# A change to a kernel

A Trainium2 kernel in raw Bass. Each change is traced through the code before it is run; then its result is given, and at the end why.

## The inputs

From the reference program:

~~~python
D_MODEL = 1024
BATCH = 1
SEQ = 1024
DEPTH = 1
ML_WIDTH = D_MODEL // 2
ML_HEADS = 4
ML_HEAD_DIM = ML_WIDTH // ML_HEADS
ML_CHUNK = 128
G_WIDTH = D_MODEL // 4
G_HEADS = 4
G_HEAD_DIM = G_WIDTH // G_HEADS
G_CHUNK = 128
C_WIDTH = D_MODEL // 4
C_GROUPS = 4
CONV_WIDTH = 31
MIX_WIDTH = ML_WIDTH + G_WIDTH + C_WIDTH
P_IN = 4 * ML_WIDTH + 2 * ML_HEADS + 2 * G_WIDTH + 2 * C_WIDTH
N_EXPERTS = 16
N_GROUPS = 4
EXPERTS_PER_GROUP = N_EXPERTS // N_GROUPS
TOP_K = 2
D_EXPERT = D_MODEL // 2
DEEPNORM_ALPHA = (2.0 * DEPTH) ** 0.25
DEEPNORM_BETA = (8.0 * DEPTH) ** -0.25
LN_EPS = 1e-5
kernel_name = "hybrid_mlstm_gmlp_conv_groupmoe_deepnorm"
~~~

The reference program's inputs, by name, type and shape:

~~~text
x: float32 [1, 1024, 1024]
w_in: float32 [1, 1024, 3080]
b_in: float32 [1, 3080]
mlstm_norm_w: float32 [1, 512]
gmlp_norm_w: float32 [1, 256]
gmlp_norm_b: float32 [1, 256]
gmlp_ws: float32 [1, 4, 128, 128]
gmlp_bs: float32 [1, 4, 128]
conv_w: float32 [1, 31, 256]
conv_b: float32 [1, 256]
conv_norm_w: float32 [1, 256]
conv_norm_b: float32 [1, 256]
w_out: float32 [1, 1024, 1024]
ln1_w: float32 [1, 1024]
ln1_b: float32 [1, 1024]
router_w: float32 [1024, 16]
router_b: float32 [16]
w_gate: float32 [1, 16, 1024, 512]
w_up: float32 [1, 16, 1024, 512]
w_down: float32 [1, 16, 512, 1024]
ln2_w: float32 [1, 1024]
ln2_b: float32 [1, 1024]
~~~

## The kernel

This version passes the check below. Parts that the changes do not touch are left out, as marked.

~~~python
from contextlib import ExitStack
import concourse.bass as bass
import numpy as np
from concourse import mybir
F32 = mybir.dt.float32
F32R = mybir.dt.float32r
I32 = mybir.dt.int32
BF16 = mybir.dt.bfloat16
ALU = mybir.AluOpType
AF = mybir.ActivationFunctionType
AX = mybir.AxisListType
P = 128
D = 1024
SEQ = 1024
KC = D // P
T = SEQ // P
# ... lines 17 to 46 left out
PASSES = ((0, 0), (1, 0), (0, 1))
PRIMED = 1
class Chunk:
    def __init__(self, c, n, r):
        self.c, self.n, self.r, self.b = c, n, r, n % 2
    def plus(self, d):
        n = self.n + d
        return Chunk(self.c + d, n, self.r + (n // 2 - self.n // 2))
def chunk_steps(eng, step, own=None):
# ... lines 56 to 80 left out
    def link(self, ins):
        self.eng.wait_ge(self.sem, self.done(ins))
# ... lines 83 to 87 left out
def hybrid_kernel(nc, x, w_in, b_in, mlstm_norm_w, gmlp_norm_w, gmlp_norm_b, gmlp_ws, gmlp_bs,
# ... lines 89 to 91 left out
    with ctx:
# ... lines 93 to 111 left out
        x1_dram = dram("x1_scratch", (SEQ, D))
        y_dram = dram("y_scratch", ((TILES_MAX + 1) * P, D))
# ... lines 114 to 122 left out
        arena = sb("arena", [P, 12352 + 2048])
# ... lines 124 to 131 left out
        def at(phase, *shape):
            n = int(np.prod(shape))
            o = used[phase]
            used[phase] = o + n
            assert used[phase] <= NF, (phase, used[phase])
            v = work[:, o:o + n]
            if len(shape) == 2:
                v = v.rearrange("p (a b) -> p a b", a=shape[0])
            elif len(shape) == 3:
                v = v.rearrange("p (a b c) -> p a b c", a=shape[0], b=shape[1])
            return v
# ... lines 143 to 190 left out
        tok = sb("token_index", [P, 32], I32)
# ... lines 192 to 213 left out
        hb0 = at("b", GW)
        nmask = at("b", P)
        used["b"] = 4 * 512
        og0 = at("b", HEADS, DH)
        ha = at("b", HEADS, DH)
        C = at("b", HEADS, DH + 1)
        rw = at("b", KC, NE)
        used["b"] = 5 * 512 + MLW + 2 * GW + HEADS * P
        ln1 = at("b", 2, D)
        kin = [at("b", HEADS, DH), halves(spare[:, 0:MLW])]
        qin = [at("b", HEADS, P), halves(spare[:, MLW:2 * MLW])]
        nm = [at("b", HEADS, P), halves(spare[:, 2 * MLW:3 * MLW])]
        vau = [at("b", HEADS, DH + 1), halves(spare[:, 2304:2304 + HEADS * (DH + 1)])]
        og = [og0, halves(spare[:, 3 * MLW:4 * MLW])]
        hbin = [hb0, spare[:, 4 * MLW:4 * MLW + GW]]
        xin = [rows[:, 0], rows[:, 3]]
        x1s, x1T = rows[:, 1], rows[:, 2]
        rt = work[:, 0:5 * T * NE].rearrange("p (i t e) -> p i t e", i=5, t=T)
        used["c"] = 5 * T * NE
        whole = arena[:, 12352:14400].bitcast(BF16)
        hot_lo = whole[:, 0:2 * T * P].rearrange("p (i n) -> p i n", n=P)
        hot_hi = whole[:, 2 * T * P:2 * T * (P + 64)].rearrange("p (i n) -> p i n", n=64)
        disp = whole[:, 2 * T * (P + 64):2 * T * (P + 64) + T * NE].rearrange("p (t e) -> p t e", t=T)
        ones_bf = whole[:, 2 * T * (P + 64) + T * NE:2 * T * (P + 64) + T * NE + P]
        stri = whole[:, 2 * T * (P + 64) + T * NE + P:2 * T * (P + 64) + T * NE + 2 * P]
        pairs = at("c", T * NG, 6)
        gsc = at("c", T, NG)
        gsel = at("c", T, NG)
        mx = at("c", T)
        cnt = at("c", 5, NE)
        more_than = at("c", NE, T - 1)
        partf = at("c", 2, 2, T)
        hot_tile = at("c", 2 * T, 32)
# ... lines 247 to 255 stand in the diff
        psum = ctx.enter_context(nc.psum_tensor("banks", [P, 8, 512], F32))
        def bank(i):
            return psum[:, i, :]
        def by_rows(v):
            return v.partition_broadcast(P)
        bias_loads = [(b_tm[:, i, 0:w], by_rows(b_in[0, c:c + w])) for i, (c, w) in
                       enumerate(((C_GATE, 2 * HEADS + GW), (C_GV, GW), (C_K, MLW), (C_V, MLW), (C_O, MLW)))]
        first_bias, small_loads = bias_loads[0], bias_loads[1:]
        small_loads += [(wsl, gmlp_ws[0].rearrange("h t s -> t h s")),
                        (mlw, by_rows(mlstm_norm_w[0])), (gnw[:, 0, :], by_rows(gmlp_norm_w[0])), (gnw[:, 1, :], by_rows(gmlp_norm_b[0])),
                        (packed[0:TAPS, :], conv_w[0, :, 0:P]), (packed[TAPS:2 * TAPS, :], conv_w[0, :, P:CW]),
                        (packed[68:72, :], gmlp_bs[0]),
                        (packed[72:76, :], b_in[0, C_Q:C_Q + MLW].rearrange("(f p) -> f p", p=P)),
                        (packed[76:80, :], b_in[0, C_CA:C_CA + 2 * CW].rearrange("(f p) -> f p", p=P)),
                        (rb, by_rows(router_b))]
        small_loads += [(packed[62 + 2 * i:64 + 2 * i, :], v[0].rearrange("(f p) -> f p", p=P)) for i, v in enumerate((conv_b, conv_norm_w, conv_norm_b))]
        SMALL_LOADS = len(small_loads)
        st_full = [sem(f"stage{i}_loaded") for i in range(UNITS)]
        small_in, bias_in = sem("small_loaded"), sem("first_bias_loaded")
        made = sem("constants_made")
        xt_ready, xt_hi, xt_lo = sem("x_transposed"), sem("x_hi"), sem("x_lo")
        w_hi, w_lo, w_free = sem("weights_hi"), sem("weights_lo"), sem("weights_used")
        proj_done, proj_read = sem("projected"), sem("projection_read")
        act_done = sem("projection_activated")
        og_ready = sem("output_gate_ready")
        ev_out = [sem(f"spill{i}_stored") for i in range(4)]
        dve_own, act_own = sem("dve_own"), sem("act_own")
        ws_ready, ws_read = sem("ws_transposed"), sem("ws_copied")
        gv_stats, gv_rstd, z_ready, z_mixed, hb_ready, hb_out = (
            sem(n) for n in ("gv_stats", "gv_rstd", "z_ready", "z_mixed", "hb_ready", "hb_stored"))
        g_ln, g_logf, g_sums, g_u, g_uT, g_cm, g_back, g_m, g_bc, g_w, g_we, g_wk, g_nmT, g_nm, nm_out = (
            sem(n) for n in ("gate_log", "logf_ready", "gate_sums", "gate_u", "gate_u_transposed",
                             "cummax_ready", "cummax_back", "m_ready", "m_broadcast", "gate_args", "gate_weights",
                             "state_weights", "negM_transposed", "negM_rows", "negM_stored"))
        cv_sum, cv_mid, cv_sq, cv_var, cv_rstd, cv_norm, cv_done = (
# ... lines 291 to 307 left out
        rt_exp, dispatch_ready, rank_ps, hot_ready, tok_ps, tok_ready = (
# ... lines 309 to 349 left out
        def each_tile(eng, regs, body, own=None):
            g_reg, low, high = (eng.alloc_register(f"{regs}_{n}") for n in ("tile", "counts", "later_counts"))
            eng.reg_mov(g_reg, 0)
            for i, reg in enumerate((low, high)):
# ... lines 354 to 379 left out
        def sp_experts(sp):
# ... lines 381 to 387 left out
            sp.wait_ge(tok_ready, 1)
# ... lines 389 to 415 left out
        def final(t, i):
            n = 3 * (t % SETS) + i
            return arena[:, n * D:(n + 1) * D] if n < 14 else last_rows
        def pool_experts(pool, own):
            def gather(j, first=False):
                if not first:
                    pool.wait_ge(xe_in, 16 * j)
                pool.tensor_copy(tok1, tok[:, bass.ds(j, 1)]).then_inc(idx_ready, 1)
# ... lines 424 to 429 left out
                pool.indirect_dma_start(out=xe, out_offset=None, in_=x1_dram,
                                        in_offset=bass.IndirectOffsetOnAxis(ap=tok1, axis=0)).then_inc(xe_in, 16)
            pool.wait_ge(x1_out, PRIMED + 16 * T)
            pool.wait_ge(tok_ready, 1)
# ... lines 434 to 437 left out
            for i, src in enumerate((ln2_w[0], ln2_b[0])):
# ... lines 439 to 450 left out
            for t in range(T):
# ... lines 452 to 454 left out
                pool.tensor_tensor(final(t, 0), final(t, 0), ln2[:, 1, :], ALU.add).then_inc(out_ready, 1)
        def pe_experts(pe):
# ... lines 457 to 468 left out
            last.then_inc(tok_ps, 1)
            def transpose_rows(j):
                pe.wait_ge(xe_in, j * 16 + 16)
                for k in range(KC):
                    last = pe.transpose(psum[:, 4 + k // 4, (k % 4) * P:(k % 4 + 1) * P], xe[:, k:D:KC], ident[:, :])
# ... lines 474 to 479 left out
            def body(e, g, last_tile, more):
                pe.wait_ge(xe_lo, g + 1)
                for k in range(KC):
                    if k % 2 == 0:
                        pe.wait_ge(xw_lo, e * UNITS + k // 2 + 1)
                    for i, (hx, hw) in enumerate(PASSES):
                        last = pe.matmul(bank(0), XR[:, hx, k, :], wg[:, hw, k, :], start=(k == 0 and i == 0), stop=(k == KC - 1 and i == 2))
# ... lines 487 to 489 left out
                for a in range(2):
                    for k in range(KC):
# ... lines 492 to 495 left out
                        for i, (hx, hw) in enumerate(PASSES):
                            last = pe.matmul(bank(up_bank[a])[:, 0:DH2], XR[:, hx, k, :], wu[:, hw, k, a * DH2:(a + 1) * DH2],
# ... lines 498 to 504 left out
                for f in range(FC):
# ... lines 506 to 508 left out
                    for i, (hx, hw) in enumerate(PASSES):
                        for half in range(2):
                            last = pe.matmul(bank(2 + half), HR[:, hx, f, :], wd[:, hw, f, half * 512:half * 512 + 512],
# ... lines 512 to 570 left out
        def dve_experts(dve, own):
# ... lines 572 to 581 left out
            own.link(dve.tensor_scalar(rtv(0), rtv(0), 1.0, None, ALU.add))
            own.link(dve.reciprocal(rtv(0), rtv(0)))
            own.link(dve.tensor_tensor(rtv(1), rtv(0), rb.unsqueeze(1).to_broadcast([P, T, NE]), ALU.add))
            v = grp(rtv(1))
            dve.tensor_tensor(pairs[:, :, 0:3], v[:, :, 0:3], v[:, :, 1:4], ALU.add)
            dve.tensor_tensor(pairs[:, :, 3:5], v[:, :, 0:2], v[:, :, 2:4], ALU.add)
            own.link(dve.tensor_tensor(pairs[:, :, 5:6], v[:, :, 0:1], v[:, :, 3:4], ALU.add))
            own.link(dve.tensor_reduce(gsc.rearrange("p t g -> p (t g)"), pairs, AX.X, ALU.max))
            def first_max(dst, src, desc, n):
                own.link(dve.tensor_reduce(mx, src, AX.X, ALU.max))
                own.link(dve.tensor_tensor(dst, src, over(mx, n), ALU.is_equal))
                own.link(dve.tensor_tensor(dst, dst, desc.unsqueeze(1).to_broadcast([P, T, n]), ALU.mult))
# ... lines 594 to 597 left out
            own.link(dve.tensor_tensor(grp(rtv(2)), grp(rtv(1)), gflat.unsqueeze(2).to_broadcast([P, T * NG, EG]), ALU.mult))
            own.link(dve.tensor_scalar(gsel, gsel, 1.0, -NEG, ALU.subtract, ALU.mult))
            own.link(dve.tensor_tensor(grp(rtv(2)), grp(rtv(2)), gflat.unsqueeze(2).to_broadcast([P, T * NG, EG]), ALU.add))
            first_max(rtv(3), rtv(2), i_desc, NE)
            own.link(dve.scalar_tensor_tensor(rtv(2), rtv(3), -3.0e38, rtv(2), ALU.mult, ALU.add))
            first_max(rtv(4), rtv(2), i_desc, NE)
            dve.tensor_tensor(disp, rtv(3), rtv(4), ALU.add).then_inc(dispatch_ready, 1)
            dve.wait_ge(rank_ps, 1)
            own.link(dve.tensor_copy(cnt[:, 0, :], bank(1)[:, 0:NE]))
            own.link(dve.tensor_tensor(more_than, cnt[:, 0:1, :].rearrange("p a e -> p (a e)").unsqueeze(2).to_broadcast([P, NE, T - 1]),
                                       i_thr.unsqueeze(1).to_broadcast([P, NE, T - 1]), ALU.is_gt))
            own.link(dve.tensor_reduce(cnt[:, 1, :], more_than, AX.X, ALU.add))
            own.link(dve.tensor_tensor(packing, cnt[0:1, 1, :].rearrange("p (a e) -> p a e", a=2), place[0:1].unsqueeze(1).to_broadcast([1, 2, NE // 2]), ALU.mult))
            own.link(dve.tensor_reduce(packed_sum, packing, AX.X, ALU.add))
            dve.tensor_copy(ntiles[0:1, 0:2], packed_sum)
            own.link(dve.tensor_scalar(cnt[:, 2, :], cnt[:, 1, :], 1.0, float(P), ALU.add, ALU.mult))
            dve.memset(cnt[:, 4, :], 0.0)
            own.link(dve.memset(hot_lo[:, 0, :], 0.0))
            own.link(dve.tensor_tensor_scan(cnt[:, 3, :], cnt[:, 2, :], cnt[:, 4, :], 0.0, ALU.add, ALU.add))
            dve.tensor_scalar(ntiles[0:1, 2:3], cnt[0:1, 3, NE - 1:NE], 1.0 / P, None, ALU.mult)
            own.link(dve.tensor_tensor(cnt[:, 4, :], cnt[:, 3, :], cnt[:, 2, :], ALU.subtract))
            own.link(dve.tensor_tensor(rtv(1), bank(0)[:, 0:T * NE].rearrange("p (t e) -> p t e", t=T),
                                       cnt[:, 4:5, :].to_broadcast([P, T, NE]), ALU.add))
            for i in range(2):
                own.link(dve.tensor_tensor(rtv(2), rtv(3 + i), rtv(1), ALU.mult))
                own.link(dve.tensor_reduce(slot[:, i, :], rtv(2), AX.X, ALU.add))
            own.link(dve.tensor_copy(sloti[:, :, :], slot))
            own.link(dve.tensor_scalar(parts[:, 0], sloti[:, :, :], P - 1, None, ALU.bitwise_and))
            own.link(dve.tensor_scalar(parts[:, 1], sloti[:, :, :], 7, None, ALU.logical_shift_right))
            own.link(dve.tensor_copy(partf, parts[:, :, :, :]))
            dve.tensor_tensor(hot_lo, i_lo.unsqueeze(1).to_broadcast([P, 2 * T, P]),
                              partf[:, 0].rearrange("p a t -> p (a t)").unsqueeze(2).to_broadcast([P, 2 * T, P]), ALU.is_equal)
            own.link(dve.tensor_tensor(hot_tile, i_lo[:, 0:32].unsqueeze(1).to_broadcast([P, 2 * T, 32]),
                                       partf[:, 1].rearrange("p a t -> p (a t)").unsqueeze(2).to_broadcast([P, 2 * T, 32]), ALU.is_equal))
            dve.tensor_scalar(hot_hi[:, :, 0:32], hot_tile, i_tok[:, 0:1], None, ALU.mult)
# ... lines 633 to 647 stand in the diff
            def rows_lo(j):
                dve.wait_ge(xe_hi, j + 1)
                dve.tensor_tensor(XR[:, 1], psum[:, 4:6, :].rearrange("p a (k n) -> p (a k) n", n=P), XR[:, 0].bitcast(F32),
                                  ALU.subtract).then_inc(xe_lo, 1)
            for u in range(6):
                split_lo(0, u)
            rows_lo(0)
            for u in range(6, UNITS):
                split_lo(0, u)
            def hidden(g, a):
                half = slice(a * DH2, (a + 1) * DH2)
                dve.wait_ge(up_ps, 2 * g + a + 1)
                dve.wait_ge(sil_sb, g + 1)
                dve.tensor_tensor(hid[:, half], sil[:, half], bank(up_bank[a])[:, 0:DH2], ALU.mult).then_inc(hid_sb, 1)
            def hidden_lo(g, a):
                dve.wait_ge(hr_hi, 2 * g + a + 1)
                dve.tensor_tensor(HR[:, 1, 2 * a:2 * a + 2], bank(hidT_bank[a])[:, 0:DH2].rearrange("p (f n) -> p f n", f=2),
                                  HR[:, 0, 2 * a:2 * a + 2].bitcast(F32), ALU.subtract).then_inc(hr_lo, 1)
            def body(e, g, last_tile, more):
                def split(*units):
                    if last_tile and more:
                        for u in units:
                            split_lo(e + 1, u)
                split(0)
                hidden(g, 0)
                split(1, 2)
                hidden_lo(g, 0)
                hidden(g, 1)
                split(3)
                hidden_lo(g, 1)
                rows_lo(g + 1)
                split(4, 5, 6, 7, 8, 9, 10, 11)
            each_tile(dve, "dve", body, own)
            def gated(t, i):
                xr = final(t, 2)
                return dve.scalar_tensor_tensor(xr, final(t, i), gatew[:, i, t:t + 1], xr, ALU.mult, ALU.add)
            for t in range(T + 1):
# ... lines 685 to 688 left out
                if t > 0:
# ... lines 690 to 692 left out
                    dve.scalar_tensor_tensor(shift_f[:, t - 1:t], mv_f[:, t - 1, 0:1], -1.0, r, ALU.mult, ALU.mult).then_inc(fin_rstd, 1)
# ... lines 694 to 702 left out
                if t > 0:
                    dve.wait_ge(fin_norm, t)
                    dve.tensor_tensor(final(t - 1, 0), final(t - 1, 1), ln2[:, 0, :], ALU.mult).then_inc(scaled_ready, 1)
        @block.sync
        def _(sp):
# ... lines 708 to 711 left out
            for c0, width in GROUPS:
                for u in range(4):
                    if 4 <= n < 12:
                        sp.wait_ge(xt_ready, n % 8 + 1)
                    elif n >= 12:
                        sp.wait_ge(w_lo, n - 8 + 1)
# ... lines 718 to 723 left out
            for k in range(KC):
                sp.wait_ge(w_lo, n - 8 + 1)
# ... lines 726 to 744 left out
            def step(ch):
                ahead = ch.plus(2)
# ... lines 747 to 751 left out
                if ch.n >= 2:
                    store_x1(ch.plus(-2))
# ... lines 754 to 768 left out
            sp.wait_ge(w_lo, 28 + 4)
# ... lines 770 to 773 left out
            for i, v in enumerate((ln1_w, ln1_b)):
# ... lines 775 to 779 left out
        def _(pool):
# ... lines 781 to 789 left out
            for i in range(NE // 2):
                pool.memset(place[:, i:i + 1], float(T ** i))
# ... lines 792 to 801 left out
            def mask(ch):
                v = nm[ch.b]
                pool.wait_ge(nm_in[ch.b], 16 * ch.r + 16)
                pool.tensor_tensor(v, v, nmask.unsqueeze(1).to_broadcast([P, HEADS, P]), ALU.add).then_inc(nm_masked, 1)
            def weigh_v(ch):
# ... lines 807 to 810 left out
                pool.tensor_tensor(vw, vau[b], w4[:, 0, bass.ds(ch.c * HEADS, HEADS)].unsqueeze(2).to_broadcast([P, HEADS, DH + 1]),
                                   ALU.mult).then_inc(vw_sb, 1)
# ... lines 813 to 834 left out
                    pool.wait_ge(hb_ready, 4)
                    pool.dma_start(hb_dram.rearrange("(t p) n -> p t n", p=P), ug).then_inc(hb_out, 16)
                    own.link(pool.memset(nmask, 0.0))
                    own.link(pool.affine_select(out=nmask, in_=nmask, compare_op=ALU.is_ge, fill=NEG, base=0,
                                                pattern=[[1, P]], channel_multiplier=-1))
                    pool.wait_ge(hb_out, 16)
                    pool.memset(vau[0][:, :, DH:DH + 1], 1.0).then_inc(ones_col, 1)
            def step(ch):
                if ch.n < T - 1:
                    weigh_v(ch.plus(1))
                if ch.n < T - 2:
                    mask(ch.plus(2))
            mask(Chunk(1, 1, 0))
            pool.wait_ge(w_lo, 28 + 4)
            pool.memset(vau[1][:, :, DH:DH + 1], 1.0).then_inc(ones_col, 1)
            pool.wait_ge(ones_col, 2)
            chunk_steps(pool, step)
            pool_experts(pool, own)
        @block.tensor
        def _(pe):
            pe.wait_ge(made, 2)
            def transpose_x(t):
                pe.wait_ge(st_full[t], 16)
                if t >= 2:
                    pe.wait_ge(xt_lo, t - 1)
                b = 4 + 2 * (t % 2)
                for k in range(KC):
                    last = pe.transpose(psum[:, b + k // 4, (k % 4) * P:(k % 4 + 1) * P], stage[:, t, k:D:KC], ident[:, :])
                last.then_inc(xt_ready, 1)
            def group(g, width, features, turn=0, first=False, jobs=range(JOBS)):
                for j in jobs:
                    if not (first and j < 4):
                        pe.wait_ge(proj_read, g * JOBS + j - 3)
                    b = bank(j % 4)
# ... lines 869 to 875 stand in the diff
                                                 start=(k == 0 and i == 0), stop=(k == KC - 1 and i == 2))
                            else:
                                last = pe.matmul(b[:, 0:width], xT[:, hx, k, j * P:(j + 1) * P], wc[:, hw, k, 0:width],
                                                 start=(k == 0 and i == 0), stop=(k == KC - 1 and i == 2))
                        if j == JOBS - 1 and k % 2 == 1 and k < KC - 1:
                            last.then_inc(w_free, 1)
                    last.then_inc(proj_done, 1)
            transpose_x(0)
            for j in range(JOBS):
                if j + 1 < T:
                    transpose_x(j + 1)
                pe.wait_ge(xt_lo, j + 1)
                group(0, GROUPS[0][1], False, first=True, jobs=[j])
            pe.wait_ge(made, 3)
            for h in range(HEADS):
                pe.transpose(bank(4)[:, h * P:(h + 1) * P], wsl[:, h, :], ident[:, :])
            pe.wait_ge(small_in, 16 * SMALL_LOADS)
            pe.transpose(bank(5)[:, 0:80], packed, ident[0:80, 0:80]).then_inc(ws_ready, 1)
            group(1, GROUPS[1][1], False)
            pe.wait_ge(g_logf, 1)
            pe.matmul(bank(5)[:, 0:NC_], tri[:, :], gt[:, 2, :], start=True, stop=True)
            pe.matmul(bank(5)[:, NC_:2 * NC_], ones[:, :], gt[:, 2, :], start=True, stop=True).then_inc(g_sums, 1)
            group(2, GROUPS[2][1], True, turn=2)
            pe.wait_ge(g_u, 1)
            pe.transpose(bank(5)[0:NC_, 128:256], uS, ident[:, :])
            pe.transpose(bank(5)[0:NC_, 256:384], gt[:, 6, :], ident[:, :]).then_inc(g_uT, 1)
            group(3, GROUPS[3][1], True)
            pe.wait_ge(g_cm, 1)
            pe.transpose(bank(5)[:, 384:384 + NC_], gT[0:NC_, 0, :], ident[0:NC_, 0:NC_])
            pe.transpose(bank(5)[0:1, 448:448 + NC_], gT[0:NC_, 1, 0:1], ident[0:NC_, 0:NC_]).then_inc(g_back, 1)
            pe.wait_ge(z_ready, 1)
            pe.wait_ge(ws_read, 1)
            for h in range(HEADS - 1):
                pe.matmul(bank((4, 6, 7)[h]), wsT[:, h, :], gvs[:, :, h * GHD:(h + 1) * GHD], start=True, stop=True).then_inc(z_mixed, 1)
# ... lines 910 to 918 left out
            def channel_sums(src, signal):
                for half in range(2):
                    for f in range(2):
                        last = pe.matmul(bank(6 + half), ones[:, :], src[:, f, half * 512:half * 512 + 512], start=(f == 0), stop=(f == 1))
# ... lines 923 to 939 left out
                pe.wait_ge(kq_in[ch.b], 32 * ch.r + 32)
                pe.wait_ge(kT_sb, ch.c + 1)
                for h in range(HEADS):
                    last = pe.matmul(bank(1)[:, h * P:(h + 1) * P], kT[:, h, :], qin[ch.b][:, h, :], start=True, stop=True)
                last.then_inc(st_ps, 1)
            def numerators(ch):
                c, b = ch.c, ch.b
                pe.wait_ge(v_in[b], 16 * ch.r + 16)
                pe.wait_ge(ones_col, 1 if ch.n == 0 else 2)
                pe.wait_ge(pt_sb, c + 1)
                pe.wait_ge(c_sb, c + 1)
                if ch.n >= 3:
                    pe.wait_ge(lg_read, PRIMED + c - 2)
                elif ch.n >= 1:
                    pe.wait_ge(num_sb, c)
                    pe.wait_ge(lg_read, PRIMED + c - 2)
                for h in range(HEADS):
                    o = (h % 2) * (DH + 1)
                    pe.matmul(psum[:, 4 + h // 2, o:o + DH + 1], qin[b][:, h, :], C[:, h, :], start=True, stop=True)
                for h in range(HEADS):
                    o = (h % 2) * (DH + 1)
                    last = pe.matmul(psum[:, 2 + h // 2, o:o + DH + 1], nm[b][:, h, :], vau[b][:, h, :], start=True, stop=True)
                last.then_inc(ii_ps, 1)
            def state_products(ch):
                pe.wait_ge(vw_sb, ch.c + 1)
                pe.wait_ge(inter_sb, ch.c + 1)
                for h in range(HEADS):
                    o = (h % 2) * (DH + 1)
                    last = pe.matmul(psum[:, 4 + h // 2, o:o + DH + 1], kin[ch.b][:, h, :], vw[:, h, :], start=True, stop=True)
                last.then_inc(state_ps, 1)
            def out_projection(ch, half, ks):
                if half == 0:
                    pe.wait_ge(xr_lo, ch.c + 1)
# ... lines 973 to 979 stand in the diff
                    last.then_inc(y_half, 1)
            def transpose_x1(ch):
                pe.wait_ge(ln1_in, 48)
                pe.wait_ge(x1_ready, ch.c + 1)
                if ch.n < T - 2:
                    pe.wait_ge(num_sb, ch.c + 3)
                else:
                    pe.wait_ge(num_sb, T)
                    pe.wait_ge(lg_read, PRIMED + ch.c)
                for k in range(KC):
                    last = pe.transpose(psum[:, 2 + k // 4, (k % 4) * P:(k % 4 + 1) * P], x1s[:, k:D:KC], ident[:, :])
                last.then_inc(x1T_ps, 1)
            def route(ch):
                pe.wait_ge(x1T_sb, ch.c + 1)
                for k in range(KC):
                    last = pe.matmul(bank(2)[:, 0:NE], x1T[:, k * P:(k + 1) * P], rw[:, k, :], start=(k == 0), stop=(k == KC - 1))
                last.then_inc(lg_ps, 1)
            def transpose_h(ch):
                pe.wait_ge(ha_ready, ch.c + 1)
                pe.wait_ge(og_hb_in[ch.b], 32 * ch.r + 32)
                if ch.n < T - 1:
                    pe.wait_ge(kT_sb, ch.c + 2)
                    pe.wait_ge(pt_sb, ch.c + 2)
                for h in range(HEADS):
                    pe.transpose(bank(0)[:, h * P:(h + 1) * P], ha[:, h, :], ident[:, :])
                for k in range(2):
                    last = pe.transpose(bank(1)[:, k * P:(k + 1) * P], hbin[ch.b][:, k * P:(k + 1) * P], ident[:, :])
                last.then_inc(hT_ps, 1)
            def step(ch):
                n = ch.n
                mixes, projects, routes = n < T, 1 <= n <= T, n >= 2
# ... lines 1011 to 1018 stand in the diff
                if n < T - 1:
                    transpose_k(ch.plus(1))
                if projects:
                    out_projection(ch.plus(-1), 1, range(KC // 2))
                if n < T - 1:
                    scores(ch.plus(1))
                if routes:
                    transpose_x1(ch.plus(-2))
                if mixes:
                    transpose_h(ch)
                if projects:
                    out_projection(ch.plus(-1), 1, range(KC // 2, KC))
                if routes:
                    route(ch.plus(-2))
            pe.wait_ge(proj_read, 7 * JOBS)
            transpose_k(Chunk(0, 0, 0))
            scores(Chunk(0, 0, 0))
            chunk_steps(pe, step)
            pe_experts(pe)
        @block.scalar
        def _(act):
            own = Links(act, act_own, "act_links")
            def x_hi(t):
                act.wait_ge(xt_ready, t + 1)
                b = 4 + 2 * (t % 2)
                act.activation(xT[:, 0, :, t * P:(t + 1) * P], psum[:, b:b + 2, :].rearrange("p a (k n) -> p (a k) n", n=P),
                               AF.Copy).then_inc(xt_hi, 1)
            def split_hi(g, u):
                n, width = 4 * g + u, GROUPS[g][1]
                act.wait_ge(st_full[staged_slot(n)], staged_count(n))
                if g and u < 3:
                    act.wait_ge(w_free, 3 * (g - 1) + u + 1)
                elif g:
# ... lines 1052 to 1108 left out
            def copy_kT(ch):
                act.wait_ge(kT_ps, ch.c + 1)
                act.activation(kT, bank(0).rearrange("p (h n) -> p h n", h=HEADS), AF.Copy).then_inc(kT_sb, 1)
            def decays(ch):
                act.wait_ge(nm_masked, ch.c + 1)
                for h in range(HEADS):
                    v = nm[ch.b][:, h, :]
                    last = act.activation(v, v, AF.Exp, bias=uS[:, bass.ds(ch.c * HEADS + h, 1)])
                last.then_inc(e_sb, 1)
            def scale_inter(ch):
                act.wait_ge(ii_ps, ch.c + 1)
                if ch.n:
                    act.wait_ge(h_stats, ch.c)
                for h in range(HEADS):
                    o = (h % 2) * (DH + 1)
                    last = act.activation(num[:, h, :], psum[:, 4 + h // 2, o:o + DH + 1], AF.Copy,
                                          scale=w4[:, 2, bass.ds(ch.c * HEADS + h, 1)])
                last.then_inc(inter_sb, 1)
            def deviation(dst, var, eps, stats, count, signal):
                act.wait_ge(stats, count)
                act.activation(dst, var, AF.Sqrt, bias=eps).then_inc(signal, 1)
            def copy_x1T(ch):
                act.wait_ge(x1T_ps, PRIMED + ch.c + 1)
                act.wait_ge(lg_ps, PRIMED + ch.c)
                act.activation(x1T, psum[:, 2:4, :].rearrange("p a n -> p (a n)"), AF.Copy).then_inc(x1T_sb, 1)
            def split_h(ch):
                hi = XRb[ch.b][:, 0]
                act.wait_ge(hT_ps, ch.c + 1)
                if ch.n >= 2:
                    act.wait_ge(y_half, 2 * ch.c - 2)
                act.activation(hi[:, 0:4, :], bank(0).rearrange("p (h n) -> p h n", h=HEADS), AF.Copy)
                act.activation(hi[:, 4:6, :], bank(1)[:, 0:256].rearrange("p (h n) -> p h n", h=2), AF.Copy)
                act.activation(hi[:, 6:8, :], acc[:, :, bass.ds(ch.c * P, P)], AF.Copy).then_inc(xr_hi, 1)
            def step(ch):
                n = ch.n
                if 1 <= n < T - 1:
                    decays(ch.plus(1))
                if n >= 2:
                    deviation(rs_c, mv_c[:, 1:2], LN_EPS, r_stats, ch.c - 1, r_std)
                if n < T:
                    scale_inter(ch)
# ... lines 1150 to 1167 stand in the diff
            for j in range(5, JOBS):
                output_gate(j)
            copy_kT(Chunk(0, 0, 0))
            split_wout(range(4))
            chunk_steps(act, step, own)
            act_experts(act, own)
        @block.vector
        def _(dve):
            own = Links(dve, dve_own, "dve_links")
            own.link(dve.memset(gT[:, 2, :], 0.0))
            def x_lo(t):
                dve.wait_ge(xt_hi, t + 1)
                b = 4 + 2 * (t % 2)
                dve.tensor_tensor(xT[:, 1, :, t * P:(t + 1) * P], psum[:, b:b + 2, :].rearrange("p a (k n) -> p (a k) n", n=P),
                                  xT[:, 0, :, t * P:(t + 1) * P].bitcast(F32), ALU.subtract).then_inc(xt_lo, 1)
            def split_lo(g, u):
                n, width = 4 * g + u, GROUPS[g][1]
                dve.wait_ge(w_hi, n + 1)
                dve.tensor_tensor(wc[:, 1, 2 * u:2 * u + 2, 0:width],
                                  staged_unit(n)[:, 0:2 * width].rearrange("p (k n) -> p k n", k=2),
                                  wc[:, 0, 2 * u:2 * u + 2, 0:width].bitcast(F32), ALU.subtract).then_inc(w_lo, 1)
            x_lo(0)
            for u in range(4):
                split_lo(0, u)
            dve.wait_ge(w_lo, 4)
            own.link(dve.memset(cpad[:, :, 0:TAPS - 1], 0.0))
            x_lo(1)
            dve.wait_ge(bias_in, 16)
            f_pre, i_pre = gates[:, :, HEADS:2 * HEADS], gates[:, :, 0:HEADS]
            def tab(r):
                return gt[:, r, :].rearrange("p (t h) -> p t h", t=T)
            for g in range(2):
                for t in range(T):
# ... lines 1201 to 1206 left out
                    if g == 0:
                        o = 2 * HEADS
                        dve.tensor_tensor(gates[:, t, :], bank(t % 4)[:, 0:o], b_tm[:, 0, 0:o], ALU.add)
                    if n >= 2:
                        dve.wait_ge(act_done, n - 1)
                    dve.tensor_tensor(ev[:, t % 2, 0:GW], bank(t % 4)[:, o:o + GW], b_tm[:, g, o:o + GW], ALU.add).then_inc(proj_read, 1)
# ... lines 1213 to 1228 left out
            def gate_sums():
# ... lines 1230 to 1233 left out
                dve.tensor_tensor(gt[:, 6, :], gt[:, 4, :], uS, ALU.add).then_inc(g_u, 1)
            for j in range(JOBS):
# ... lines 1236 to 1239 left out
                f, half = (j // 2 + 2) % 4, j % 2
                dve.wait_ge(proj_done, n + 1)
                if f >= 2:
                    dve.tensor_scalar(acc[:, f - 2, half * 512:half * 512 + 512], bank(j % 4), bq_fm[:, 4 + f:5 + f], None,
                                      ALU.add).then_inc(proj_read, 1)
                else:
                    dve.wait_ge(act_done, 2 * T + 4)
                    dve.scalar_tensor_tensor(cpad[:, f, TAPS - 1 + half * 512:TAPS - 1 + half * 512 + 512], bank(j % 4),
                                             bq_fm[:, 4 + f:5 + f], acc[:, f, half * 512:half * 512 + 512],
                                             ALU.add, ALU.mult).then_inc(proj_read, 1)
# ... lines 1250 to 1253 left out
            def tap(i):
                for f in range(2):
                    if i == 0:
                        last = dve.tensor_scalar(acc[:, f, :], cpad[:, f, 0:SEQ], convw[:, f, 0:1], convc[:, 0, f:f + 1], ALU.mult, ALU.add)
                    else:
                        last = dve.scalar_tensor_tensor(acc[:, f, :], cpad[:, f, i:i + SEQ], convw[:, f, i:i + 1], acc[:, f, :],
                                                        ALU.mult, ALU.add)
# ... lines 1261 to 1263 left out
            def z_norm():
                dve.wait_ge(gv_rstd, 1)
                for t in range(T):
                    last = dve.tensor_scalar(gvs[:, t, :], gvs[:, t, :], mv_a[:, t, 0:1], rs_a[:, t:t + 1], ALU.subtract, ALU.mult)
                own.link(last)
                own.link(dve.tensor_tensor(gvs, gvs, gnw[:, 0:1, :].to_broadcast([P, T, GW]), ALU.mult))
                dve.tensor_tensor(gvs, gvs, gnw[:, 1:2, :].to_broadcast([P, T, GW]), ALU.add).then_inc(z_ready, 1)
            def cummax():
                dve.wait_ge(g_uT, 1)
                own.link(dve.tensor_tensor_scan(gT[0:NC_, 0, :], gT[0:NC_, 2, :], bank(5)[0:NC_, 128:256], -3.0e38, ALU.add, ALU.max))
                dve.tensor_reduce(gT[0:NC_, 1, 0:1], bank(5)[0:NC_, 256:384], AX.X, ALU.max).then_inc(g_cm, 1)
            def m_scan():
# ... lines 1276 to 1279 left out
                for h in range(HEADS):
                    last = dve.tensor_tensor_scan(grow[0:1, 1, h:NC_:HEADS], gt[0:1, 4, h:NC_:HEADS], grow[0:1, 0, h:NC_:HEADS], 0.0,
                                                  ALU.add, ALU.max)
                own.link(last)
                dve.tensor_copy(grow[0:1, 2, HEADS:NC_], grow[0:1, 1, 0:NC_ - HEADS]).then_inc(g_m, 1)
            def mix_z(h):
                dve.wait_ge(z_mixed, h + 1)
                v = ug[:, :, h * GHD:(h + 1) * GHD]
                dve.scalar_tensor_tensor(v, bank((4, 6, 7, 4)[h]).rearrange("p (t n) -> p t n", t=T), bs_col[:, h:h + 1], v,
                                         ALU.add, ALU.mult).then_inc(hb_ready, 1)
            def gate_args():
# ... lines 1291 to 1294 left out
                own.link(dve.tensor_tensor(gt[:, 5, :], gt[:, 4, :], gt[:, 9, :], ALU.add))
                dve.tensor_tensor(w4[:, 1, :], gt[:, 5, :], gt[:, 8, :], ALU.subtract)
                dve.tensor_tensor(w4[:, 2, :], gt[:, 9, :], gt[:, 7, :], ALU.subtract)
                dve.scalar_tensor_tensor(w4[:, 3, :], gt[:, 3, :], -1.0, gt[:, 7, :], ALU.mult, ALU.subtract)
                dve.tensor_scalar(gt[:, 0, :], gt[:, 7, :], -1.0, None, ALU.mult).then_inc(g_w, 1)
            def weigh_og(j):
                s = j % 4
                dve.wait_ge(act_done, 2 * T + 4 + j + 1)
                dve.tensor_tensor(ev[:, s, :], ev[:, s, :], mlw, ALU.mult).then_inc(og_ready, 1)
            cvr = gvs.rearrange("p t n -> p (t n)").rearrange("p (f n) -> p f n", f=2)
            s, taps = 0, 1
            for g in range(3, 7):
                for j in range(JOBS):
# ... lines 1308 to 1314 left out
                    if g == 3:
                        dve.tensor_scalar(ev[:, s % 4, :], bank(j % 4), bq_fm[:, j // 2:j // 2 + 1], None, ALU.add).then_inc(proj_read, 1)
                    else:
                        dve.tensor_tensor(ev[:, s % 4, :], bank(j % 4), b_tm[:, g - 2, :], ALU.add).then_inc(proj_read, 1)
# ... lines 1319 to 1339 left out
                    if g == 6 and j == 3:
                        dve.wait_ge(g_we, 1)
                        dve.tensor_scalar(w4[:, 0, :], w4[:, 0, :], KSCALE, None, ALU.mult).then_inc(g_wk, 1)
                    if g == 6 and j >= 1:
                        weigh_og(j - 1)
                    if g == 6 and j == 2:
                        dve.wait_ge(cv_sum, 1)
                        for f in range(2):
                            last = dve.scalar_tensor_tensor(acc[:, f, :], psum[:, 6:8, :].rearrange("p a n -> p (a n)"), -1.0 / CW,
                                                            acc[:, f, :], ALU.mult, ALU.add)
                        last.then_inc(cv_mid, 1)
                    if g == 6 and j == 6:
                        dve.wait_ge(cv_rstd, 1)
                        for f in range(2):
                            last = dve.tensor_tensor(acc[:, f, :], acc[:, f, :], cvr[:, 0, :], ALU.mult)
# ... lines 1355 to 1357 left out
            def split_wout(ks):
                for k in ks:
                    dve.wait_ge(w_hi, 28 + k + 1)
                    dve.tensor_tensor(wo[:, 1, k, :], staged_unit(28 + k), wo[:, 0, k, :].bitcast(F32), ALU.subtract).then_inc(w_lo, 1)
            def weigh_scores(ch):
# ... lines 1363 to 1365 left out
                dve.scalar_tensor_tensor(v, bank(1).rearrange("p (h n) -> p h n", h=HEADS), KSCALE, v, ALU.mult, ALU.mult).then_inc(pt_sb, 1)
            def residual1(ch, half):
                v = xin[ch.b][:, half * 512:half * 512 + 512]
                dve.wait_ge(x_in[ch.b], 16 * ch.r + 16)
                dve.wait_ge(y_half, 2 * ch.c + half + 1)
                dve.scalar_tensor_tensor(v, v, ALPHA, bank(6 + half), ALU.mult, ALU.add).then_inc(y_summed, 1)
# ... lines 1372 to 1377 left out
            def norm1(ch):
# ... lines 1379 to 1381 left out
                own.link(dve.tensor_scalar(v, v, mv_c[:, 0:1], rs_c, ALU.subtract, ALU.mult))
            def scale1(ch):
                v = xin[ch.b]
                dve.wait_ge(ln1_in, 48)
                own.link(dve.tensor_tensor(v, v, ln1[:, 0, :], ALU.mult))
                dve.wait_ge(x1_out, PRIMED + 16 * ch.c)
                dve.wait_ge(x1T_ps, PRIMED + ch.c)
                dve.tensor_tensor(x1s, v, ln1[:, 1, :], ALU.add).then_inc(x1_ready, 1)
            def sum_numerators(ch):
                dve.wait_ge(inter_sb, ch.c + 1)
                for i in range(2):
                    v = num[:, 2 * i:2 * i + 2, :]
                    last = dve.tensor_tensor(v, psum[:, 2 + i, 0:2 * (DH + 1)].rearrange("p (h n) -> p h n", h=2), v, ALU.add)
                last.then_inc(num_sb, 1)
            def update_state(ch):
                dve.wait_ge(state_ps, ch.c + 1)
                for h in range(HEADS):
                    o = (h % 2) * (DH + 1)
                    last = dve.scalar_tensor_tensor(C[:, h, :], C[:, h, :], w4[:, 1, bass.ds(ch.c * HEADS + h, 1)],
                                                    psum[:, 4 + h // 2, o:o + DH + 1], ALU.mult, ALU.add)
                last.then_inc(c_sb, 1)
            def divide(ch):
                dve.wait_ge(num_sb, ch.c + 1)
                d = num[:, :, DH:DH + 1]
                own.link(dve.scalar_tensor_tensor(den.unsqueeze(2), d, -1.0, d, ALU.mult, ALU.max))
# ... lines 1407 to 1410 left out
                own.link(dve.tensor_tensor(ha, num[:, :, 0:DH], den.unsqueeze(2).to_broadcast([P, HEADS, DH]), ALU.mult))
# ... lines 1412 to 1417 left out
            def finish_h(ch):
                dve.wait_ge(h_std, ch.c + 1)
                own.link(dve.reciprocal(rs_b, rs_b))
                for h in range(HEADS):
                    last = dve.tensor_scalar(ha[:, h, :], ha[:, h, :], mv_b[:, h, 0:1], rs_b[:, h:h + 1], ALU.subtract, ALU.mult)
                own.link(last)
                dve.wait_ge(og_hb_in[ch.b], 32 * ch.r + 32)
                dve.tensor_tensor(ha, ha, og[ch.b], ALU.mult).then_inc(ha_ready, 1)
# ... lines 1426 to 1436 left out
            def step(ch):
                n = ch.n
                mixes, projects, norms = n < T, 1 <= n <= T, n >= 2
                if norms:
                    residual1(ch.plus(-2), 1)
                    statistics1(ch.plus(-2))
                    norm1(ch.plus(-2))
# ... lines 1444 to 1448 left out
                if norms:
                    scale1(ch.plus(-2))
                if mixes:
                    finish_h(ch)
                if n < T - 1:
                    weigh_scores(ch.plus(1))
                if mixes:
                    update_state(ch)
                if projects:
                    residual1(ch.plus(-1), 0)
                if n == 0:
                    dve.wait_ge(cv_done, 1)
# ... lines 1461 to 1464 left out
                if norms:
                    read_logits(ch.plus(-2))
# ... lines 1467 to 1474 left out
def kernel(**inputs):
# ... lines 1476 to 1483 left out
    args.append(nc.dram_tensor("out_dram", (1, SEQ, D), F32, kind="ExternalOutput").ap())
# ... lines 1485 to 1487 left out
~~~

## The check

Each version is built for the chip and then run in the instruction-level simulator with its race detector on. The run must end, and the outputs must be finite and agree with the reference within bounds. A version can fail by a data race, a semaphore race, a deadlock, NaN or inf, wrong values, a read of memory that it has not written, or a refusal by the build. The simulator fills memory that was never written with NaN and refuses most reads of bytes that still belong to an earlier tile.

## Change 1, to the kernel above

~~~diff
--- before.py
+++ after.py
@@ -247,9 +247,9 @@
         tok_sum = at("c", 64)
         packing = at("c", 2, NE // 2)[0:1]
         packed_sum = at("c", 2)[0:1]
-        xe = at("d", D)
         sil = at("d", DE)
         hid = at("d", DE)
+        xe = at("d", D)
         ys = at("d", D)
         ln2 = at("d", 2, D)
         last_rows = at("d", D)
@@ -633,15 +633,15 @@
             for i in range(2):
                 last = dve.tensor_tensor(hot_hi[:, i * T:(i + 1) * T, 32:64], hot_tile[:, i * T:(i + 1) * T, :], over(i_lo[:, 0:T], 32), ALU.mult)
             last.then_inc(hot_ready, 1)
+            dve.wait_ge(tok_ps, 1)
+            own.link(dve.tensor_copy(tok_sum, bank(2)[:, 0:64]))
+            dve.scalar_tensor_tensor(tok[:, :], tok_sum[:, 32:64], float(P), tok_sum[:, 0:32], ALU.mult, ALU.add).then_inc(tok_ready, 1)
             for i in range(2):
                 own.link(dve.tensor_tensor(rtv(2), rtv(3 + i), rtv(0), ALU.mult))
                 own.link(dve.tensor_reduce(gatew[:, i, :], rtv(2), AX.X, ALU.add))
             own.link(dve.tensor_tensor(mx, gatew[:, 0, :], gatew[:, 1, :], ALU.add))
             own.link(dve.reciprocal(mx, mx))
             own.link(dve.tensor_tensor(gatew, gatew, mx.unsqueeze(1).to_broadcast([P, 2, T]), ALU.mult))
-            dve.wait_ge(tok_ps, 1)
-            own.link(dve.tensor_copy(tok_sum, bank(2)[:, 0:64]))
-            dve.scalar_tensor_tensor(tok[:, :], tok_sum[:, 32:64], float(P), tok_sum[:, 0:32], ALU.mult, ALU.add).then_inc(tok_ready, 1)
             def split_lo(e, u):
                 dve.wait_ge(xw_hi, e * UNITS + u + 1)
                 dve.tensor_tensor(unit_split(u, 1), unit_slot(u), unit_split(u, 0).bitcast(F32), ALU.subtract).then_inc(xw_lo, 1)
@@ -869,7 +869,7 @@
                     for k in range(KC):
                         if j == 0 and k % 2 == 0:
                             pe.wait_ge(w_lo, g * 4 + k // 2 + 1)
-                        for i, (hx, hw) in enumerate(((0, 0), (1, 0), (0, 1))):
+                        for i, (hx, hw) in enumerate(PASSES):
                             if features:
                                 f, half = (j // 2 + turn) % 4, j % 2
                                 last = pe.matmul(b, wc[:, hw, k, f * P:(f + 1) * P], xT[:, hx, k, half * 512:half * 512 + 512],
@@ -973,7 +973,9 @@
                 if ks[0] == 0 and ch.n >= 1:
                     pe.wait_ge(y_summed, 2 * ch.c - 1 + half)
                 for k in ks:
-                    for i, (hx, hw) in enumerate(((0, 0), (1, 0), (0, 1))):
+                    if ch.n == 0 and half == 0:
+                        pe.wait_ge(w_lo, 28 + k + 1)
+                    for i, (hx, hw) in enumerate(PASSES):
                         last = pe.matmul(bank(6 + half), XRb[ch.b][:, hx, k, :], wo[:, hw, k, half * 512:half * 512 + 512],
                                          start=(k == 0 and i == 0), stop=(k == KC - 1 and i == 2))
                 if ks[-1] == KC - 1:
@@ -1011,8 +1013,6 @@
                 if mixes:
                     numerators(ch)
                 if projects:
-                    if n == 1:
-                        pe.wait_ge(w_lo, 28 + KC)
                     out_projection(ch.plus(-1), 0, range(KC))
                 if mixes:
                     state_products(ch)
@@ -1150,18 +1150,19 @@
                     if n == 0:
                         split_wout(range(4, 6))
                     deviation(rs_b, mv_b[:, :, 1], ML_EPS, h_stats, ch.c + 1, h_std)
+                if n < T - 1:
+                    copy_kT(ch.plus(1))
                 if n == 0:
+                    decays(ch.plus(1))
                     act.wait_ge(cv_norm, 1)
                     for f in range(2):
                         last = act.activation(acc[:, f, :], acc[:, f, :], AF.Silu, scale=convc[:, 1, f:f + 1], bias=convc[:, 2, f:f + 1])
                     last.then_inc(cv_done, 1)
                     split_wout(range(6, KC))
-                if n < T - 1:
-                    copy_kT(ch.plus(1))
-                if n == 0:
-                    decays(ch.plus(1))
                 if n >= 2:
                     copy_x1T(ch.plus(-2))
+                if n == 0:
+                    act.wait_ge(cv_done, 1)
                 if n < T:
                     split_h(ch)
             decays(Chunk(0, 0, 0))
~~~

### Trace

1. Hunks in order.
 - Work phase "d": order becomes `sil`, `hid`, `xe`; total unchanged.
 - `dve_experts`: the `tok_ps` wait, the `tok_sum` copy and the `tok` write (`tok_ready`) move above the `gatew` block.
 - `group`: inline tuple becomes `PASSES`.
 - `out_projection`: per-k waits `w_lo` 28+k+1 when `ch.n == 0 and half == 0`; `PASSES` again. The PE step drops `w_lo >= 28 + KC`.
 - ACT step: `copy_kT` for the next chunk, and `decays` at n=0, move above the `cv_norm` wait, Silu and `split_wout(range(6, KC))`; a `cv_done` wait precedes `split_h`.

2. Layout. `used["c"]` starts at 5*8*16 = 640. `pairs` 640-832, `gsc` to 864, `gsel` to 896, `mx` 896-904, `cnt` to 984, `more_than` to 1096, `partf` to 1128, `hot_tile` to 1640, `tok_sum` 1640-1704, `packing` to 1720, `packed_sum` to 1722. The start of "d" is left out; a start of 0 is assumed. Then old `xe` was 0-1024; new `sil` is 0-512, `hid` 512-1024 and `xe` 1024-2048. `ys` stays at 2048 and `ln2` at 3072.

3. Does the earlier gather overwrite what `gatew` still reads? After `tok_ready` = 1, Pool gathers into `xe`. DVE still uses rtv(0), rtv(2), rtv(3) and rtv(4) (all below 640) and `mx` (896-904). `xe` starts at 1024, so they are disjoint. At the old offset this would have raced; the two hunks belong together.

4. What does new `xe` cover? The tail of `more_than`, `partf`, `hot_tile`, `tok_sum` and the packing buffers. The `more_than` reduction is linked. `partf` and `hot_tile` are last read before `hot_ready`, and the final reader carries that increment on a FIFO engine; `tok_ps` and `tok_ready` come later. `tok_sum` is read by the very instruction that raises `tok_ready`. Columns 1722-2048 hold only phase "a" and "b" data; Pool also waits `x1_out` for all 8 chunks, and `tok_ready` follows routing. Closed as far as the printed users go.

5. Can `sil` or `hid` land on rtv or `mx` too soon? A gate product needs `pe.wait_ge(xe_lo, g + 1)`; for g=0 that comes from `rows_lo(0)`, behind the `gatew` block, whose instructions are each linked. `hidden` is later still. Closed. The SP code released by `tok_ready` is partly left out; the remaining DVE reads are in work and `gatew`.

6. Does the move starve PE? `tok_ps` needs `hot_ready`, already raised above the new wait. None of the printed PE signals needs `gatew`. `tok_sum` is linked before `tok` reads it. `gatew` is first used in `gated`, after its linked final multiply. No cycle.

7. `PASSES` is ((0, 0), (1, 0), (0, 1)): same values, same `i` for start and stop.

8. Output projection. Step n=1 calls `out_projection(ch.plus(-1), 0, range(KC))`, where ch.n is 0. Waits are 29 at k=0, 33 at k=4, 36 at k=7. DVE `split_wout` waits `w_hi` 28+k+1, then increments `w_lo` once per k in order, so both halves of `wo[:, :, k]` exist. Half 1 of chunk 0 follows on PE with 36 already met. Chunk 1 has no wait and needs none. Bank 6 was used by channel sums, but `xr_lo` 1 follows Silu and `cv_norm`, hence those reads. Closed.

9. ACT at n=0: does early `copy_kT(1)` wait for something behind Silu? It needs `kT_ps` 2. PE step 0 runs numerators (`pt_sb` 1, `c_sb` 1), `state_products` (`vw_sb` 1, `inter_sb` 1), then `transpose_k(1)`. `scale_inter(0)` precedes it on ACT. `transpose_k`'s own waits are left out. None of the printed waits on this path is `cv_done` or `w_hi` 35.

10. `decays(1)` needs `nm_masked` 2, from Pool `mask(Chunk(1, 1, 0))`, and `nm_in[1]`, gated by `w_lo` 32. ACT has already run `split_wout(range(4))`. The DVE placement is left out, but nothing for units 0-3 needs Silu. DVE's printed `cv_done` wait sits after `weigh_scores(1)`; `e_sb` 2 now arrives sooner. No cycle appears.

11. Hazards of the order: `kT` is read by scores(0), earlier on PE than `transpose_k(1)`, and matmuls complete in order. Bank 0 is rewritten by `transpose_h(0)` only after `kT_sb` 2 and `pt_sb` 2.

12. `split_h(0)` reads `acc`, written by two Silu instructions; the last raises `cv_done` to 1, and the new wait follows that increment on ACT, so it cannot hang and orders the read.

13. Forecast: a pass. The riskiest access is the gather into `xe` beside the `gatew` block, closed by `xe` following `sil` and `hid`, clear of rtv and `mx`. Remaining doubt is the start of "d" and the hidden `transpose_k` and DVE step lines.

Verdict before the run: it passes the check (chance of passing: 88 in 100).

### Result

The version passed the check.

## Why change 1 passed

A near version failed with a data race:

~~~text
RaceCondition: Single-core race (core 0)
READ(arena) without proper synchronization with prior op WRITE(arena) which is Activation instruction #97, but this READ is only synchronized with Activation instructions through #96.
Prior Instruction I-4151 : ACT Activation wait:S[conv_normed]>=1 out=[dt.float32@arena_set+12352:[[14400, 128], [1, 1024]]] in=[dt.float32@arena_set+12352:[[14400, 128], [1, 1024]], dt.float32@small_set+354:[[1136, 128], [1, 1]], dt.float32@small_set+352:[[1136, 128], [1, 1]], 0] func=ActivationFunctionType.Silu 
[cut]
~~~

From that version to this one (the hunks that bear on the fault; 6 others are left out):

~~~diff
--- before.py
+++ after.py
@@ -1162,4 +1162,6 @@
                 if n >= 2:
                     copy_x1T(ch.plus(-2))
+                if n == 0:
+                    act.wait_ge(cv_done, 1)
                 if n < T:
                     split_h(ch)
~~~

The change moves `copy_kT(ch.plus(1))` and `decays(ch.plus(1))` ahead of the chunk-0 Silu. `split_h` reads `acc`, which that Silu writes on the same engine.

In the kernel before, the order came through PE. `split_h` waits `hT_ps`; `transpose_h` raises it after `pe.wait_ge(kT_sb, ch.c + 2)` and `pe.wait_ge(pt_sb, ch.c + 2)`. `copy_kT(1)` raised `kT_sb` to 2 behind the Silu in ACT's FIFO, so the wait covered the Silu. After the move that chain ends at `decays(1)`, before the Silu.

The near version shows it: ACT is "only synchronized" through #96, and #97 is the write to `arena_set+12352`, a 1024-column Silu. #96 is likely the last `decays(1)` instruction; the unnamed reader is likely `split_h`'s copy of `acc`.

`act.wait_ge(cv_done, 1)` restores the order: `cv_done` is raised by the second Silu and sits ahead of the wait, so it cannot hang.

The deciding rule is the message's: program order on one engine does not order a read after a write; a wait or an explicit drain must. The Trainium skill's VectorE page agrees, with ScalarE measured stale for an accumulator output used as the next op's `scale`. This exact read on the chip: not run.

The trace in hindsight. The forecast was right. Step 12 decided it: it names the `acc` write, the increment and the new wait. It does not say that the old order rested on `kT_sb` reaching 2 behind the Silu, nor that moving `copy_kT(1)` took that away; step 13 ranks the `xe` gather as riskiest instead. The sums of step 2 recount correctly, 640 up to 1722.

Steps 2 to 5 rest on an assumed start of "d"; step 4 also guesses what columns 1722-2048 hold. Steps 9 and 10 rest on left-out lines of `transpose_k`, `nm_in` and the DVE step. The pass settles those doubts for the simulator only.

To carry over. When instructions on one engine are reordered, check which semaphore increment used to sit behind a write and was carried back through another engine to a later reader; if it now comes before the write, the reader needs another wait that covers the write, or an explicit drain.
